# A change to a kernel

A Trainium2 kernel in Tile for eight cores. Each change is traced through the code before it is run; then its result is given, and at the end why.

## The inputs

From the reference program:

~~~python
D_MODEL = 1024
BATCH = 1
SEQ = 1024
DEPTH = 1
GLA_HEADS = 4
GLA_DK = 64
GLA_DV = 128
GLA_KEY = GLA_HEADS * GLA_DK
GLA_VAL = GLA_HEADS * GLA_DV
GLA_RANK = 16
GLA_TAU = 16.0
GLA_CHUNK = 64
SGU_HEADS = 4
SGU_CHUNK = 128
SGU_W = 512
SGU_DH = SGU_W // SGU_HEADS
CONV_GROUPS = 4
CONV_W = 512
CONV_K = 3
N_BRANCH = 3
D_FF = 2816
FFN_CONV_K = 3
EPS = 1e-6
IN_SPLITS = (GLA_KEY, GLA_KEY, GLA_VAL, GLA_VAL, GLA_RANK, SGU_W, SGU_W, CONV_W, CONV_W, CONV_W, N_BRANCH * D_MODEL)
IN_COLS = 2 * GLA_KEY + 2 * GLA_VAL + GLA_RANK + 2 * SGU_W + 3 * CONV_W + N_BRANCH * D_MODEL
kernel_name = 'hybrid_gla_sgu_shortconv_convffn'
_first_inputs = setup_float32
_narrow_inputs = setup_float32
~~~

The reference program's inputs, by name, type and shape, before any split over the cores:

~~~text
x: bfloat16 [1, 1024, 1024]
norm_mix: bfloat16 [1, 1024]
w_in: bfloat16 [1, 1024, 7184]
gla_w_alpha: bfloat16 [1, 16, 256]
gla_b_alpha: bfloat16 [1, 256]
gla_norm: bfloat16 [1, 512]
gla_w_out: bfloat16 [1, 512, 1024]
sgu_ln_g: bfloat16 [1, 512]
sgu_ln_b: bfloat16 [1, 512]
sgu_ws: bfloat16 [1, 4, 128, 128]
sgu_bs: bfloat16 [1, 4, 128]
sgu_w_out: bfloat16 [1, 512, 1024]
conv_w: bfloat16 [1, 3, 512]
conv_w_out: bfloat16 [1, 512, 1024]
w_o: bfloat16 [1, 1024, 1024]
norm_ffn: bfloat16 [1, 1024]
ffn_w_up: bfloat16 [1, 1024, 5632]
ffn_conv_w: bfloat16 [1, 3, 5632]
ffn_conv_b: bfloat16 [1, 5632]
ffn_w_down: bfloat16 [1, 2816, 1024]
norm_final: bfloat16 [1024]
~~~

## The kernel

This version passes the check below.

~~~python
import ml_dtypes
import numpy as np
import concourse.bass as bass
from concourse import mybir
from concourse.replica_groups import PhysicalAddress, get_dma_mask_from_physical, logical_to_physical_core_id
BF = mybir.dt.bfloat16
F32 = mybir.dt.float32
AF = mybir.ActivationFunctionType
ALU = mybir.AluOpType
AX = mybir.AxisListType
GROUPS = [list(range(8))]
EPS = 1e-6
DFF = 2816
XS = set("xt junk".split())
EARLY = set("""xoc wgt2 wgt1 wgt0 wvs wqk wsu wcc wcx wcb wg hT v_t gv_t a_t gjunk aT q_b k_b
k_s q_s k_e q_m kT scm mx u_b cc_b pcv t1 t2 t3 th sg vn x_b0 x_b1 x_b2""".split())
MID = set("x_g0 x_g1 x_g2 sta cs sp eb enb osq sgr".split())
LATE = set("wdn ub x_a cw cv mg sq h2 xn fj fo".split())
FC = 352
FT = (128, 128, 96)
def input_shard_spec():
    h = ("core_b", "hbm")
    return {
        "x": (None, "core_a", None),
        "gla_w_alpha": (None, None, h),
        "gla_b_alpha": (None, h),
        "gla_norm": (None, h),
        "sgu_ln_g": (None, h),
        "sgu_ln_b": (None, h),
        "sgu_ws": (None, h, None, None),
        "sgu_bs": (None, h, None),
        "conv_w": (None, None, h),
    }
def kernel(tc, ins, outs):
    nc = tc.nc
    V, S, P, T, G = nc.vector, nc.scalar, nc.gpsimd, nc.tensor, nc.sync
    x = ins["x"][0]
    w_in = ins["w_in"][0].rearrange("(k p) c -> p k c", p=128)
    out = outs[0][0]
    vpid = V.partition_id()
    vhf4 = V.snap((vpid // 4) * 4)
    vhd = V.snap(vpid % 4)
    with tc.sbuf_pool(name="sb", bufs=1) as sb, \
            tc.sbuf_pool(name="dy", bufs=1) as dy, \
            tc.psum_pool(name="pa", bufs=5) as pa, \
            tc.psum_pool(name="pb", bufs=3) as pb:
        offs = {}
        pos_x, pos_e, pos_m, pos_l = [0], [20480], [0], [0]
        def at(cnt, shape, dt, name):
            n = int(np.prod(shape[1:])) * (2 if dt == BF else 4)
            t = dy.tile(shape, dt, name=name, offset=cnt[0])
            offs[name] = cnt[0]
            cnt[0] += (n + 31) // 32 * 32
            return t
        def st(shape, dt, name):
            if name in XS:
                return at(pos_x, shape, dt, name)
            if name in EARLY:
                return at(pos_e, shape, dt, name)
            if name in MID:
                return at(pos_m, shape, dt, name)
            if name.rstrip("012345") in LATE:
                return at(pos_l, shape, dt, name)
            return sb.tile(shape, dt, name=name)
        def big(name):
            return pa.tile([128, 512], F32, name=name, tag="A")
        def sml(shape, dt, name):
            return pb.tile(shape, dt, name=name, tag="B")
        r_st = st([128, 8, 8], F32, "r_st")
        r_sm = st([128, 8, 130], BF, "r_sm")
        r_b = [st([128, 8, 64], BF, f"r_b{b}") for b in range(3)]
        r_g = [st([128, 8, 256 if b == 1 else 128], BF, f"r_g{b}") for b in range(3)]
        r_hh = [st([128, 4096], BF, f"r_hh{h}") for h in range(2)]
        r_h = [[r_hh[h][:, 2048 * q:2048 * q + 2048].rearrange("p (r f) -> p r f", r=8) for q in range(2)] for h in range(2)]
        r_a = [st([128, 8, 192], BF, f"r_a{h}") for h in range(2)]
        r_rs = [st([128, 8, 64], F32, f"r_rs{h}") for h in range(2)]
        r_o = [r_hh[0][:].rearrange("p (r f) -> p r f", r=8)]
        for g in range(2):
            r_o.append(r_hh[1][:, 2048 * g:2048 * g + 2048].rearrange("p (r f) -> p r f", r=8))
        shared = [r_st, r_sm, *r_b, *r_g, *r_hh, *r_rs, *r_a]
        scr = st([128, 4], F32, "scr")
        V.memset(scr[:], 1.0)
        ones = st([128, 128], BF, "ones")
        V.memset(ones[:], 1.0)
        eye = np.eye(128, dtype=np.float32)
        up = np.triu(np.ones((128, 128), np.float32))
        blk = up.copy()
        blk[0:64, 64:128] = 0
        cst_d = nc.inline_tensor(np.concatenate([eye, up, blk], 1).astype(ml_dtypes.bfloat16), name="cst_d")
        cst = st([128, 384], BF, "cst")
        nmx = st([128, 8], BF, "nmx")
        S.dma_start(out=cst[:], in_=cst_d[:, :])
        with nc.allow_non_contiguous_dma(reason="one column of scales"):
            S.dma_start(out=nmx[:], in_=ins["norm_mix"][0].rearrange("(k p) -> p k", p=128))
        ident, upper, cmask = cst[:, 0:128], cst[:, 128:256], cst[:, 256:384]
        S.activation(scr[:, 1:2], scr[:, 0:1], AF.Sqrt)
        wout = [st([128, 4, 1024], BF, f"wo_{b}") for b in range(3)]
        def wout_load(b, q):
            nme = ("gla_w_out", "sgu_w_out", "conv_w_out")[b]
            src = ins[nme][0].rearrange("(k p) c -> p k c", p=128)
            load(out=wout[b][:, 2 * q:2 * q + 2, :], in_=src[:, 2 * q:2 * q + 2, :])
        loads = []
        def load(**kw):
            d = G.dma_start(**kw)
            depth = 3 if len(loads) < 10 else 2
            if len(loads) >= depth:
                tc.add_manual_dep(d.ins, loads[-depth].ins.name, mybir.DependencyInfo(
                    mybir.DependencyClass.Sync, mybir.DependencyReason.DATA), reason="queue depth")
            loads.append(d)
            return d
        xt = st([128, 4, 1024], BF, "xt")
        for i in range(4):
            load(out=xt[:, i, :], in_=x[128 * i:128 * i + 128, :])
        pid = G.partition_id()
        hd = G.snap(pid % 4)
        wgt = [st([128, 8, 256], BF, f"wgt{b}") for b in range(3)]
        def wgt_load(b):
            load(out=wgt[b][:], in_=w_in[:, :, bass.ds(hd * 256 + 4112 + 1024 * b, 256)])
        def wload(name, off):
            t = st([128, 8, 128], BF, name)
            load(out=t[:], in_=w_in[:, :, bass.ds(hd * 128 + off, 128)])
            return t
        wgt_load(2)
        wvs = st([128, 8, 272], BF, "wvs")
        wqk = st([128, 8, 128], BF, "wqk")
        load(out=wvs[:, :, 0:128], in_=w_in[:, :, bass.ds(hd * 128 + 512, 128)])
        load(out=wvs[:, :, 128:256], in_=w_in[:, :, bass.ds(hd * 128 + 2064, 128)])
        load(out=wvs[:, :, 256:272], in_=w_in[:, :, 1536:1552])
        load(out=wqk[:, :, 0:64], in_=w_in[:, :, bass.ds(hd * 64, 64)])
        load(out=wqk[:, :, 64:128], in_=w_in[:, :, bass.ds(hd * 64 + 256, 64)])
        wcc = wload("wcc", 3088)
        wcx = wload("wcx", 3600)
        wcb = wload("wcb", 2576)
        wsu = wload("wsu", 1552)
        wg = wload("wg", 1024)
        xoc = st([128, 4, 256], BF, "xoc")
        load(out=xoc[:], in_=x.rearrange("(i p) c -> p i c", p=128)[:, :, bass.ds(hd * 256, 256)])
        wgt_load(1)
        wgt_load(0)
        hfm_d = nc.inline_tensor(np.repeat(np.array([0, 0, 0, 0, 1, 1, 1, 1], np.float32)[:, None], 128, 1), name="hfm_d")
        hfm = st([128, 1], F32, "hfm")
        load(out=hfm[:], in_=hfm_d[bass.ds(pid, 1), :].rearrange("a p -> p a"))
        for b in (1, 2, 0):
            for q in range(2):
                wout_load(b, q)
        wo = st([128, 8, 1024], BF, "wo")
        src = ins["w_o"][0].rearrange("(k p) c -> p k c", p=128)
        for q in range(4):
            load(out=wo[:, 2 * q:2 * q + 2, :], in_=src[:, 2 * q:2 * q + 2, :])
        gF = st([128, 512], BF, "gF")
        gQ = st([128, 256], BF, "gQ")
        pr_np = np.concatenate([np.tile(np.eye(m, dtype=np.float32), (128 // m, 128 // m)) for m in (64, 32)], 1)
        pair_d = nc.inline_tensor(pr_np, name="pair_d")
        pair = st([128, 256], F32, "pair")
        wup = st([128, 8, 704], BF, "wup")
        src = ins["ffn_w_up"][0].rearrange("(k p) c -> p k c", p=128)
        rmask = st([64, 8, 64], BF, "rmask")
        V.memset(rmask[:], 1.0)
        V.memset(rmask[:, :, 0:1], 0.0)
        ones8 = st([64, 8], F32, "ones8")
        V.memset(ones8[:], 1.0)
        mhalf = st([128, 4], F32, "mhalf")
        V.memset(mhalf[:], -0.5)
        s_e = st([128, 130], BF, "s_e")
        V.memset(s_e[64:128, 0:128], 0.0)
        with tc.collective(replica_groups=GROUPS, shared_outs=[t[:] for t in shared], sems=16) as cc, \
                tc.manual_schedule(engines={mybir.EngineType.PE, mybir.EngineType.Activation, mybir.EngineType.SP,
                                            mybir.EngineType.Pool, mybir.EngineType.DVE}):
            sems = list(cc.sems)
            def xchg(dst, src_ap, **kw):
                sem = sems.pop(0)
                inc = cc.remote_dma_broadcast_einops(dst, src_ap, remote_sem=sem, **kw)
                cc.wait_inc(sem, inc, acquire=[dst])
            kT = st([128, 4, 2, 64], BF, "kT")
            P.memset(kT[:], 0.0)
            wrm = sml([128, 512], F32, "wrm")
            for i in range(38):
                T.matmul(wrm[:, 0:128], ones[:], ones[:], start=(i == 0), stop=(i == 37))
            pm1 = st([32, 128], BF, "pm1")
            V.memset(pm1[:], 0.0)
            P.dma_start(out=pm1[8:9, :], in_=ins["gla_norm"][:, :])
            P.dma_start(out=pm1[9:10, 0:64], in_=ins["gla_b_alpha"][:, :])
            P.dma_start(out=pm1[10:13, :], in_=ins["conv_w"][0])
            wal = st([16, 64], BF, "wal")
            P.dma_start(out=wal[:], in_=ins["gla_w_alpha"][0])
            ws_t = st([128, 128], BF, "ws_t")
            P.dma_start(out=ws_t[:], in_=ins["sgu_ws"][0, 0])
            bs_t = st([1, 128], BF, "bs_t")
            P.dma_start(out=bs_t[:], in_=ins["sgu_bs"][0])
            P.dma_start(out=pm1[13:14, :], in_=ins["sgu_ln_g"][:, :])
            lnb = st([128, 128], BF, "lnb")
            P.dma_start(out=lnb[:], in_=ins["sgu_ln_b"][0].partition_broadcast(128))
            pm2 = st([32, 128], BF, "pm2")
            V.memset(pm2[:], 0.0)
            ppid = P.partition_id()
            P.dma_start(out=pm2[0:8, :], in_=ins["norm_ffn"][0].rearrange("(k p) -> k p", p=128))
            for gv in range(2):
                for j in range(3):
                    r0 = 8 + (gv * 3 + j) * 4
                    w = FT[j]
                    P.dma_start(out=pm2[r0:r0 + 3, 0:w],
                                in_=ins["ffn_conv_w"][0][:, bass.ds(ppid * FC + DFF * gv + 128 * j, w)])
                    P.dma_start(out=pm2[r0 + 3:r0 + 4, 0:w],
                                in_=ins["ffn_conv_b"][:, bass.ds(ppid * FC + DFF * gv + 128 * j, w)])
            ss = st([128, 4], F32, "ss")
            rs = st([128, 4], F32, "rs")
            junk = st([128, 1024], BF, "junk")
            hT = st([128, 8, 512], BF, "hT")
            dg = [st([128, 128], BF, f"dg{i}") for i in range(4)]
            nmf = st([128, 8], F32, "nmf")
            V.tensor_copy(nmf[:], nmx[:])
            for i in range(4):
                S.activation(junk[:], xt[:, i, :], AF.Square, accum_out=ss[:, i:i + 1])
                S.activation(rs[:, i:i + 1], ss[:, i:i + 1], AF.Sqrt, bias=EPS, scale=1.0 / 1024)
            pts = {}
            def root(i):
                V.reciprocal(rs[:, i:i + 1], rs[:, i:i + 1])
                V.tensor_scalar(dg[i][:], ident[:], rs[:, i:i + 1], None, ALU.mult)
            def xpose(i, warm):
                for q in range(2):
                    pt = pts[i, q] = big(f"pt{i}{q}")
                    for k in range(4):
                        T.matmul(pt[:, 128 * k:128 * k + 128], xt[:, i, 512 * q + 128 * k:512 * q + 128 * k + 128], dg[i][:],
                                 start=(k == 0), stop=(k == 3))
                for w in range(warm):
                    T.matmul(wrm[:, 0:128], ones[:], ones[:], start=(w == 0), stop=(w == warm - 1))
            def evac(i, q, eng):
                dst, pt = hT[:, 4 * q:4 * q + 4, 128 * i:128 * i + 128], pts[i, q]
                if eng == "V":
                    V.tensor_tensor(dst, pt[:].rearrange("p (a b) -> p a b", a=4),
                                    nmx[:, 4 * q:4 * q + 4].unsqueeze(2).to_broadcast([128, 4, 128]), ALU.mult)
                else:
                    for k in range(4):
                        S.activation(dst[:, k, :], pt[:, 128 * k:128 * k + 128], AF.Copy, scale=nmf[:, 4 * q + k:4 * q + k + 1])
            root(0)
            xpose(0, 5)
            evac(0, 0, "V")
            root(1)
            xpose(1, 5)
            evac(0, 1, "V")
            evac(1, 0, "V")
            root(2)
            xpose(2, 0)
            root(3)
            xpose(3, 0)
            evac(1, 1, "V")
            evac(2, 1, "S")
            evac(2, 0, "V")
            evac(3, 1, "S")
            evac(3, 0, "V")
            S.activation(scr[:, 2:3], scr[:, 0:1], AF.Gelu_apprx_tanh)
            def proj(name, w, lo=0, split=False, at=None):
                p = big(name)
                if split:
                    for t in range(2):
                        for k in range(8):
                            T.matmul(p[:, 256 * t:256 * t + 256], w[:, k, lo:lo + 128], hT[:, k, 256 * t:256 * t + 256],
                                     start=(t == 0 and k == 0), stop=(t == 1 and k == 7))
                    return p
                for k in range(8):
                    if at and at[0] == k:
                        at[1]()
                    T.matmul(p[:], w[:, k, lo:lo + 128], hT[:, k, :], start=(k == 0), stop=(k == 7))
                return p
            x_g = [None] * 3
            last = []
            def gates(b, mid=None):
                if b != 1:
                    x_g[b] = st([128, 8, 2, 64], BF, f"x_g{b}")
                for j in range(2):
                    p = proj(f"pg{b}{j}", wgt[b], 128 * j, split=(b == 2 and j == 0), at=mid[j] if mid else None)
                    w = S.activation(x_g[b][:, :, j, :], p[:].rearrange("p (s t) -> p s t", s=8), AF.Tanh, scale=0.5)
                last.append(w)
                xchg(r_g[b][:], x_g[b][:].rearrange("p s j t -> p s (j t)"), rearrange="R p S f -> S p R f")
            gates(2)
            pmp = sml([128, 32], BF, "pmp")
            T.transpose(pmp[:], pm1[:], ident[0:32, 0:32])
            prm = st([128, 32], F32, "prm")
            V.tensor_copy(prm[:], pmp[:])
            gnh = st([128, 1], F32, "gnh")
            V.tensor_scalar(gnh[:], prm[:, 8:9], 0.5, None, ALU.mult)
            nba = st([128, 1], F32, "nba")
            V.tensor_scalar(nba[:], prm[:, 9:10], -1.0, None, ALU.mult)
            pws = sml([128, 128], BF, "pws")
            T.transpose(pws[:], ws_t[:], ident[:])
            wsT = st([128, 128], BF, "wsT")
            V.tensor_tensor(wsT[:], pws[:], upper[:], ALU.mult)
            v_t = st([128, 4, 128], BF, "v_t")
            gv_t = st([128, 4, 128], BF, "gv_t")
            a_t = st([128, 4, 16], BF, "a_t")
            stt = st([128, 2, 4], F32, "stt")
            gjunk = st([128, 128], BF, "gjunk")
            for i in range(4):
                p = big(f"pv{i}")
                for k in range(8):
                    T.matmul(p[:, 0:272], hT[:, k, 128 * i:128 * i + 128], wvs[:, k, :], start=(k == 0), stop=(k == 7))
                V.tensor_copy(a_t[:, i, :], p[:, 256:272])
                V.tensor_copy(v_t[:, i, :], p[:, 0:128])
                S.activation(gv_t[:, i, :], p[:, 128:256], AF.Gelu_apprx_tanh, accum_out=stt[:, 0, i:i + 1])
                V.scalar_tensor_tensor(gjunk[:], gv_t[:, i, :], 1.0, gv_t[:, i, :], ALU.mult, ALU.mult,
                                       accum_out=stt[:, 1, i:i + 1])
            pr = sml([128, 128], F32, "pr")
            T.matmul(pr[:], lnb[:], wsT[:], start=True, stop=False)
            T.matmul(pr[:], ones[0:1, :], bs_t[:], start=False, stop=True)
            rmx = st([128, 128], F32, "rmx")
            V.tensor_copy(rmx[:], pr[:])
            xchg(r_st[:], stt[:].rearrange("p a b -> p (a b)"), repeat="R p f -> S p R f")
            pa_t = sml([16, 512], BF, "pa_t")
            for i in range(4):
                T.transpose(pa_t[:, 128 * i:128 * i + 128], a_t[:, i, :], ident[:])
            aT = st([16, 512], BF, "aT")
            V.tensor_copy(aT[:], pa_t[:])
            pqk = proj("pqk", wqk)
            pz = sml([64, 512], F32, "pz")
            T.matmul(pz[:], wal[:], aT[:], start=True, stop=True)
            sp = st([64, 512], F32, "sp")
            S.activation(sp[:], pz[:], AF.Softplus, bias=nba[0:64, :], scale=-1.0)
            q_b = st([64, 512], BF, "q_b")
            k_b = st([64, 512], BF, "k_b")
            V.tensor_copy(k_b[:], pqk[64:128, :])
            S.activation(q_b[:], pqk[0:64, :], AF.Copy, scale=0.125)
            S.activation(scr[:, 3:4], scr[:, 0:1], AF.Exp)
            cs = st([64, 8, 64], F32, "cs")
            V.tensor_tensor_scan(cs[:].rearrange("p a b -> p (a b)"), rmask[:].rearrange("p a b -> p (a b)"),
                                 sp[:], 0.0, ALU.mult, ALU.add)
            pcu = st([64, 9], F32, "pcu")
            V.memset(pcu[:, 0:1], 0.0)
            V.tensor_tensor_scan(pcu[:, 1:9], ones8[:], cs[:, :, 63], 0.0, ALU.mult, ALU.add)
            eb = st([64, 512], BF, "eb")
            enb = st([64, 512], BF, "enb")
            csf = cs[:].rearrange("p a b -> p (a b)")
            S.activation(enb[:], csf, AF.Exp, scale=1.0 / 16)
            dec = st([64, 8], F32, "dec")
            S.activation(dec[:], cs[:, :, 63], AF.Exp, scale=-1.0 / 16)
            S.activation(eb[:], csf, AF.Exp, scale=-1.0 / 16)
            pex = st([64, 8], F32, "pex")
            S.activation(pex[:], pcu[:, 0:8], AF.Exp, scale=-1.0 / 16)
            k_s = st([64, 8, 64], BF, "k_s")
            q_s = st([64, 8, 64], BF, "q_s")
            k_e = st([64, 8, 64], BF, "k_e")
            q_m = st([64, 8, 64], BF, "q_m")
            fl = lambda t: t[:].rearrange("p a b -> p (a b)")
            V.tensor_tensor(fl(k_s), k_b[:], enb[:], ALU.mult)
            V.tensor_tensor(k_e[:], k_s[:], dec[:].unsqueeze(2).to_broadcast([64, 8, 64]), ALU.mult)
            dez = st([64, 8], F32, "dez")
            V.memset(dez[:, 0:1], 0.0)
            V.tensor_copy(dez[:, 1:8], dec[:, 1:8])
            V.tensor_tensor(fl(q_s), q_b[:], eb[:], ALU.mult)
            dez_v = dy.tile([64, 64, 8], F32, name="dez_v", offset=offs["wvs"])
            P.tensor_copy(dez_v[:], dez[:].unsqueeze(1).to_broadcast([64, 64, 8]))
            pcc = proj("pcc", wcc)
            cc_b = st([128, 512], BF, "cc_b")
            S.activation(cc_b[:], pcc[:], AF.Copy)
            pcx = proj("pcx", wcx)
            pke = sml([128, 4, 64], BF, "pke")
            for i in range(4):
                T.transpose(pke[:, i, :], k_e[:, 2 * i:2 * i + 2, :].rearrange("p a b -> p (a b)"), ident[0:64, 0:64])
            for p in range(2):
                V.tensor_copy(kT[64 * p:64 * p + 64, :, p, :], pke[64 * p:64 * p + 64, :, :])
            psc = big("psc")
            for i in range(4):
                T.matmul(psc[:, 128 * i:128 * i + 128], k_s[:, 2 * i:2 * i + 2, :].rearrange("p a b -> p (a b)"),
                         q_s[:, 2 * i:2 * i + 2, :].rearrange("p a b -> p (a b)"), start=(i == 0), stop=(i == 3))
            pxo = sml([128, 2, 512], BF, "pxo")
            for j in range(2):
                for i in range(4):
                    T.transpose(pxo[:, j, 128 * i:128 * i + 128], xoc[:, i, 128 * j:128 * j + 128], ident[:])
            pcv = st([128, 514], BF, "pcv")
            V.memset(pcv[:, 0:2], 0.0)
            V.tensor_tensor(pcv[:, 2:514], pcx[:], cc_b[:], ALU.mult)
            lst = st([128, 8], F32, "lst")
            V.tensor_reduce(lst[:], r_st[:, bass.ds(vhf4, 4), :].rearrange("p r c -> p c r"), AX.X, ALU.add)
            lvr = st([128, 4], F32, "lvr")
            V.tensor_scalar(lst[:], lst[:], 1.0 / 512, None, ALU.mult)
            V.tensor_tensor(lvr[:], lst[:, 0:4], lst[:, 0:4], ALU.mult)
            V.tensor_tensor(lvr[:], lst[:, 4:8], lvr[:], ALU.subtract)
            V.tensor_scalar(lvr[:], lvr[:], 0.0, EPS, ALU.max, ALU.add)
            P.tensor_tensor(lvr[:], lvr[:], mhalf[:], ALU.pow)
            P.tensor_tensor(q_m[:], q_s[:], pex[:].unsqueeze(2).to_broadcast([64, 8, 64]), ALU.mult)
            t1 = st([128, 512], BF, "t1")
            t2 = st([128, 512], BF, "t2")
            t3 = st([128, 512], BF, "t3")
            S.activation(t1[:], pcv[:, 2:514], AF.Copy, scale=prm[:, 12:13])
            x_g[1] = st([128, 8, 4, 64], BF, "x_g1")
            for j in range(2):
                S.activation(x_g[1][:, :, 2 + j, :], pxo[:, j, :].rearrange("p (s t) -> p s t", s=8), AF.Copy)
            pst = [sml([64, 64, 8], F32, f"pst{g}") for g in range(2)]
            sta = st([64, 128, 8], F32, "sta")
            lnm = st([128, 4], F32, "lnm")
            for g in range(2):
                for n in range(8):
                    T.matmul(pst[g][:, :, n], kT[:, n // 2, n % 2, :], v_t[:, n // 2, 64 * g:64 * g + 64],
                             start=(n == 0), stop=(n == 7))
                V.tensor_tensor_scan(sta[:, 64 * g:64 * g + 64, :].rearrange("p v n -> p (v n)"),
                                     dez_v[:].rearrange("p v n -> p (v n)"),
                                     pst[g][:].rearrange("p v n -> p (v n)"), 0.0, ALU.mult, ALU.add)
            V.tensor_copy(s_e[0:64, 0:128], sta[:, :, 7])
            V.tensor_copy(s_e[:, 128:130], pcv[:, 512:514])
            V.scalar_tensor_tensor(lnm[:], lst[:, 0:4], -1.0, lvr[:], ALU.mult, ALU.mult)
            xchg(r_sm[:], s_e[:], repeat="R p f -> S p R f")
            s_b = st([64, 7, 128], BF, "s_b")
            S.activation(s_b[:], sta[:, :, 0:7].rearrange("p v n -> p n v"), AF.Copy)
            vn = st([128, 4, 128], BF, "vn")
            for i in range(4):
                S.activation(vn[:, i, :], gv_t[:, i, :], AF.Identity, bias=lnm[:, i:i + 1], scale=lvr[:, i:i + 1])
            pcb = proj("pcb", wcb)
            scm = st([128, 4, 128], BF, "scm")
            V.scalar_tensor_tensor(scm[:], psc[:].rearrange("p (a b) -> p a b", a=4), 3.0e38,
                                   cmask[:].unsqueeze(1).to_broadcast([128, 4, 128]), ALU.min, ALU.mult)
            V.scalar_tensor_tensor(t2[:], pcv[:, 1:513], prm[:, 11:12], t1[:], ALU.mult, ALU.add)
            V.scalar_tensor_tensor(t3[:], pcv[:, 0:512], prm[:, 10:11], t2[:], ALU.mult, ALU.add)
            x_b = [st([128, 512], BF, f"x_b{b}") for b in range(3)]
            V.tensor_tensor(x_b[2][:], pcb[:], t3[:], ALU.mult)
            cbh = st([128, 2], F32, "cbh")
            V.tensor_copy(cbh[:], pcb[:, 0:2])
            def a2a(*bs):
                sem, inc = sems.pop(0), 0
                for b in bs:
                    inc += cc.remote_dma_broadcast_einops(r_b[b][:], x_b[b][:].rearrange("p (s t) -> p s t", s=8),
                                                          remote_sem=sem, rearrange="R p S t -> S p R t")
                cc.wait_inc(sem, inc, acquire=[r_b[b][:] for b in bs])
            psu = proj("psu", wsu)
            u_b = st([128, 512], BF, "u_b")
            S.activation(u_b[:], psu[:], AF.Gelu_apprx_tanh)
            pgo = proj("pgo", wg)
            th = st([128, 512], BF, "th")
            S.activation(th[:], pgo[:], AF.Tanh, scale=0.5)
            po = big("po")
            for i in range(4):
                T.matmul(po[:, 128 * i:128 * i + 128], v_t[:, i, :], scm[:, i, :], start=(i == 0), stop=False)
            for n in range(1, 8):
                T.matmul(po[:, 64 * n:64 * n + 64], s_b[:, n - 1, :], q_s[:, n, :], start=False, stop=False)
            smb = st([64, 128], BF, "smb")
            V.tensor_scalar(smb[:].unsqueeze(1), r_sm[0:64, bass.ds(vhd, 1), 0:128], hfm[0:64, 0:1], None, ALU.mult)
            osq = st([128, 512], BF, "osq")
            hv = st([128, 2], F32, "hv")
            V.tensor_scalar(hv[:].unsqueeze(1), r_sm[:, bass.ds(vhd, 1), 128:130], hfm[:, 0:1], None, ALU.mult)
            fx = st([128, 2], F32, "fx")
            V.tensor_scalar(fx[:], hv[:], prm[:, 10:11], None, ALU.mult)
            V.scalar_tensor_tensor(fx[:, 0:1], hv[:, 1:2], prm[:, 11:12], fx[:, 0:1], ALU.mult, ALU.add)
            V.tensor_tensor(fx[:], fx[:], cbh[:], ALU.mult)
            V.tensor_tensor(x_b[2][:, 0:2], x_b[2][:, 0:2], fx[:], ALU.add)
            def carry():
                T.matmul(po[:], smb[:], fl(q_m), start=False, stop=True)
                S.activation(osq[:], po[:], AF.Square)
            carry()
            pmx = big("pmx")
            for i in range(4):
                T.matmul(pmx[:, 128 * i:128 * i + 128], vn[:, i, :], wsT[:], start=(i == 0), stop=(i == 3))
            def pos_mm():
                pos = sml([128, 4], F32, "pos")
                for i in range(4):
                    T.matmul(pos[:, i:i + 1], osq[:, 128 * i:128 * i + 128], ones[:, 0:1], start=(i == 0), stop=(i == 3))
                ov = st([128, 4], F32, "ov")
                V.tensor_scalar(ov[:], pos[:], 1.0 / 128, EPS, ALU.mult, ALU.add)
                P.tensor_tensor(ov[:], ov[:], mhalf[:], ALU.pow)
                V.scalar_tensor_tensor(sg[:], th[:], 1.0, pgo[:], ALU.add, ALU.mult)
                V.scalar_tensor_tensor(sgr[:], po[:], gnh[:, 0:1], sg[:], ALU.mult, ALU.mult)
                for i in range(4):
                    V.tensor_scalar(odg[:, i, :], ident[:], ov[:, i:i + 1], None, ALU.mult)
            mx = st([128, 4, 128], BF, "mx")
            V.scalar_tensor_tensor(mx[:], pmx[:].rearrange("p (a b) -> p a b", a=4), prm[:, 13:14],
                                   rmx[:].unsqueeze(1).to_broadcast([128, 4, 128]), ALU.mult, ALU.add)
            V.tensor_tensor(x_b[1][:], mx[:].rearrange("p a b -> p (a b)"), u_b[:], ALU.mult)
            a2a(2, 1)
            sg = st([128, 512], BF, "sg")
            odg = st([128, 4, 128], BF, "odg")
            sgr = st([128, 512], BF, "sgr")
            def mid():
                por = sml([128, 512], F32, "por")
                for i in range(4):
                    T.matmul(por[:, 128 * i:128 * i + 128], ones[:], odg[:, i, :], start=(i == 0), stop=(i == 3))
                V.tensor_tensor(x_b[0][:], por[:], sgr[:], ALU.mult)
                a2a(0)
            gates(1, ((3, pos_mm), (4, mid)))
            gates(0)
            S.activation(scr[:, 1:2], scr[:, 0:1], AF.Sqrt)
            pmp2 = sml([128, 32], BF, "pmp2")
            T.transpose(pmp2[:], pm2[:], ident[0:32, 0:32])
            prf = st([128, 32], F32, "prf")
            V.tensor_copy(prf[:], pmp2[:])
            nfb = st([128, 8], BF, "nfb")
            V.tensor_copy(nfb[:], pmp2[:, 0:8])
            py = {}
            mg = {}
            x2, h2w = [], []
            def ymm(h, b):
                p = big(f"py{h}{b}")
                for m in range(8):
                    for d in range(4):
                        T.matmul(p[:, 64 * m:64 * m + 64], wout[b][:, d, 128 * m:128 * m + 128],
                                 r_b[b][:, 4 * h + d, :], start=(m == 0 and d == 0), stop=(m == 7 and d == 3))
                py[h, b] = p
            def gmul(h, b):
                t = st([128, 512], BF, f"mg{h}{b}")
                V.scalar_tensor_tensor(t[:].rearrange("p (r f) -> p r f", r=4), r_g[b][:, 4 * h:4 * h + 4, 0:128], 1.0,
                                       py[h, b][:].rearrange("p (r f) -> p r f", r=4),
                                       ALU.add, ALU.mult)
                mg[h, b] = t
            def madd(h, a, b):
                V.tensor_tensor(mg[h, b][:], mg[h, a][:], mg[h, b][:], ALU.add)
            xn, sq = [], []
            def womm(h, at=None):
                pc = sml([128, 512], F32, f"pc{h}")
                for m in range(8):
                    if m == 4 and at:
                        at()
                    for k in range(8):
                        T.matmul(pc[:, 64 * m:64 * m + 64], wo[:, k, 128 * m:128 * m + 128],
                                 mg[h, 0][:, 64 * k:64 * k + 64], start=(m == 0 and k == 0), stop=(m == 7 and k == 7))
                x2.append(st([128, 8, 64], BF, f"x2{h}"))
                sq.append(st([128, 8, 64], BF, f"sq{h}"))
                xn.append(st([128, 8, 64], BF, f"xn{h}"))
                return pc
            def resid(h, q, pc):
                xx = x2[h][:, 4 * q:4 * q + 4]
                V.scalar_tensor_tensor(xx.rearrange("p (d j) t -> p d j t", j=2),
                                       pc[:, 256 * q:256 * q + 256].rearrange("p (d j t) -> p d j t", d=2, j=2), 0.5,
                                       r_g[1][:, 4 * h + 2 * q:4 * h + 2 * q + 2, 128:256].rearrange("p d (j t) -> p d j t", j=2),
                                       ALU.mult, ALU.add)
                V.tensor_tensor(xn[h][:, 4 * q:4 * q + 4], xx, nfb[:, 4 * q:4 * q + 4].unsqueeze(2).to_broadcast([128, 4, 64]),
                                ALU.mult)
                if h == 0:
                    xchg(r_h[0][q], xn[0][:, 4 * q:4 * q + 4].rearrange("p a b -> p (a b)"), repeat="R p f -> S p R f")
                S.activation(sq[h][:, 4 * q:4 * q + 4], xx, AF.Square)
            def normx(h):
                pn = sml([128, 64], F32, f"pn{h}")
                for k in range(8):
                    T.matmul(pn[:], ones[:], sq[h][:, k, :], start=(k == 0), stop=(k == 7))
                sd = st([128, 64], F32, f"sd{h}")
                S.activation(sd[:], pn[:], AF.Sqrt, bias=EPS, scale=1.0 / 1024)
                h2w.append(V.reciprocal(sd[:], sd[:]))
                if h == 0:
                    xchg(r_rs[h][:], sd[:], repeat="R p f -> S p R f")
                else:
                    sem = sems.pop(0)
                    dst = r_hh[1][:].rearrange("p (r f) -> p r f", r=8)
                    inc = cc.remote_dma_broadcast_einops(dst, xn[1][:].rearrange("p a b -> p (a b)"), remote_sem=sem,
                                                         repeat="R p f -> S p R f")
                    inc += cc.remote_dma_broadcast_einops(r_rs[h][:], sd[:], remote_sem=sem, repeat="R p f -> S p R f")
                    cc.wait_inc(sem, inc, acquire=[dst, r_rs[h][:]])
            src = ins["ffn_w_up"][0].rearrange("(k p) c -> p k c", p=128)
            for gv in range(2):
                d = load(out=wup[:, :, FC * gv:FC * gv + FC], in_=src[:, :, bass.ds(pid * FC + DFF * gv, FC)])
                tc.add_manual_dep(d.ins, last[2].ins.name, mybir.DependencyInfo(
                    mybir.DependencyClass.Sync, mybir.DependencyReason.DATA), reason="behind the exchange")
            load(out=pair[:], in_=pair_d[:, :])
            for q in range(4):
                load(out=gQ[32 * q:32 * q + 32, :], in_=ins["norm_final"][256 * q:256 * q + 256].partition_broadcast(32))
            for q in range(2):
                load(out=gF[64 * q:64 * q + 64, :], in_=ins["norm_final"][512 * q:512 * q + 512].partition_broadcast(64))
            ymm(0, 1)
            gmul(0, 1)
            ymm(0, 2)
            gmul(0, 2)
            madd(0, 1, 2)
            ymm(0, 0)
            gmul(0, 0)
            madd(0, 2, 0)
            ymm(1, 1)
            gmul(1, 1)
            ymm(1, 2)
            gmul(1, 2)
            madd(1, 1, 2)
            pc0 = womm(0)
            ymm(1, 0)
            resid(0, 0, pc0)
            gmul(1, 0)
            madd(1, 2, 0)
            resid(0, 1, pc0)
            pc1 = womm(1, lambda: normx(0))
            for q in range(2):
                resid(1, q, pc1)
            wdn = []
            def second():
                normx(1)
                S.activation(scr[:, 2:3], scr[:, 0:1], AF.Silu)
                wdn.extend([st([128, 8, 1024], BF, f"wdn{j}") for j in range(3)])
                src = ins["ffn_w_down"][0].rearrange("(r q) n -> q r n", q=FC)
                for q in range(4):
                    for j in range(3):
                        d = load(out=wdn[j][0:FT[j], 2 * q:2 * q + 2, :],
                                    in_=src[128 * j:128 * j + FT[j], 2 * q:2 * q + 2, :])
                        tc.add_manual_dep(d.ins, h2w[1].ins.name, mybir.DependencyInfo(
                            mybir.DependencyClass.Sync, mybir.DependencyReason.DATA), reason="behind the exchange")
            ub = [st([128, 2 + 1024], BF, f"ub{t}") for t in range(6)]
            for t in range(6):
                V.memset(ub[t][:, 0:2], 0.0)
            x_a = [st([128, 3, 512], BF, f"x_a{h}") for h in range(2)]
            V.memset(x_a[0][96:128, 2, :], 0.0)
            V.memset(x_a[1][96:128, 2, :], 0.0)
            cv = [st([128, 512], BF, f"cv{t}") for t in range(2)]
            cw = [st([128, 512], BF, f"cw{t}") for t in range(6)]
            rk = [[r_h[0][k // 4].rearrange("p r (k t) -> p k r t", k=4)[:, k % 4] for k in range(8)],
                  [r_hh[1][:].rearrange("p (r k t) -> p k r t", r=8, k=8)[:, k] for k in range(8)]]
            def up(h, j, gv):
                n, t = FT[j], gv * 3 + j
                r0 = 8 + t * 4
                p = big(f"pu{h}{t}")
                for k in range(8):
                    T.matmul(p[0:n, :].rearrange("p (r t) -> p r t", r=8), wup[:, k, FC * gv + 128 * j:FC * gv + 128 * j + n],
                             rk[h][k], start=(k == 0), stop=(k == 7))
                if h == 0 and t == 0:
                    second()
                u = ub[t][0:n, 512 * h:512 * h + 514]
                V.tensor_tensor(u[:, 2:514], p[0:n, :], r_rs[h][0:n].rearrange("p r t -> p (r t)"), ALU.mult)
                S.activation(cw[t][0:n, :], u[:, 2:514], AF.Identity, bias=prf[0:n, r0 + 3:r0 + 4],
                             scale=prf[0:n, r0 + 2:r0 + 3])
                S.activation(cv[gv][0:n, :], u[:, 1:513], AF.Copy, scale=prf[0:n, r0 + 1:r0 + 2])
            def glu(h, j, gv):
                n, t = FT[j], gv * 3 + j
                r0 = 8 + t * 4
                c = cw[t][0:n, :]
                V.scalar_tensor_tensor(c, ub[t][0:n, 512 * h:512 * h + 512], prf[0:n, r0:r0 + 1], c, ALU.mult, ALU.add)
                V.tensor_tensor(c, c, cv[gv][0:n, :], ALU.add)
                if gv == 0:
                    S.activation(c, c, AF.Silu)
                    return
                V.tensor_tensor(x_a[h][0:n, j, :], cw[j][0:n, :], c, ALU.mult)
                if j == 2:
                    if h:
                        S.activation(scr[:, 1:2], scr[:, 0:1], AF.Sqrt)
                    xchg(r_a[h][:].rearrange("p r (j t) -> p r j t", j=3),
                         x_a[h][:].rearrange("p j (s t) -> p j s t", s=8), rearrange="R p j S t -> S p R j t")
            steps = [(h, j, gv) for h in range(2) for j in range(3) for gv in range(2)]
            for i, step in enumerate(steps):
                up(*step)
                if i:
                    glu(*steps[i - 1])
            glu(*steps[-1])
            pes = []
            def down(i, r0, r1):
                h, t0, m = ((0, 0, 64), (1, 0, 32), (1, 32, 32))[i]
                c, w = 128 // m, 8 * m
                if r0 == 0:
                    pe = big(f"pe{i}")
                    pes.append(pe)
                    for k in range(w // 128):
                        for q in range(c):
                            T.matmul(pe[m * q:m * q + m, 128 * k:128 * k + 128], x2[h][:, w // 128 * q + k, t0:t0 + m], ident[:],
                                     start=(k == 0), stop=False)
                pe = pes[i]
                for r in range(r0, r1):
                    for j in range(3):
                        n = FT[j]
                        for q in range(c):
                            T.matmul(pe[m * q:m * q + m, 0:w], r_a[h][0:n, r, 64 * j + t0:64 * j + t0 + m],
                                     wdn[j][0:n, r, w * q:w * q + w], start=False, stop=(r == 7 and j == 2))
            def gather(i, fo):
                sem = sems.pop(0)
                for arm in tc.SwitchCoreId([mybir.EngineType.Pool], n=256):
                    node, rank = arm.node_id_4, arm.logical % 8
                    phys = [logical_to_physical_core_id(arm.logical - rank + r, node, trn_type="TRN2") for r in range(8)]
                    to = PhysicalAddress.from_phys(phys[0])
                    if rank:
                        cc.remote_dma(r_o[i][:, rank, :], fo, remote_sem=sem, pid=to.pnc, routing_id=to.rid,
                                      dma_engine_mask=get_dma_mask_from_physical(phys[rank], phys[0]))
                    else:
                        inc = sum(get_dma_mask_from_physical(p, phys[0]).bit_count() for p in phys[1:])
                        cc.wait_inc(sem, inc, acquire=[r_o[i][:, 1:8, :]])
            fin = []
            def final(i):
                h, t0, m = ((0, 0, 64), (1, 0, 32), (1, 32, 32))[i]
                w = 8 * m
                pe = pes[i]
                fs = st([128, 1], F32, f"fs{i}")
                fo = st([128, w], BF, f"fo{i}")
                S.activation(fo[:], pe[:, 0:w], AF.Square, accum_out=fs[:])
                pf = sml([128, 1], F32, f"pf{i}")
                T.matmul(pf[:], pair[:, 0:128] if m == 64 else pair[:, 128:256], fs[:], start=True, stop=True)
                fr = st([128, 1], F32, f"fr{i}")
                S.activation(fr[:], pf[:], AF.Sqrt, bias=EPS, scale=1.0 / 1024)
                V.reciprocal(fr[:], fr[:])
                fin.append(V.scalar_tensor_tensor(fo[:], pe[:, 0:w], fr[:, 0:1], (gF if m == 64 else gQ)[:], ALU.mult, ALU.mult))
                gather(i, fo[:])
                return fo
            def store(i, fo, eng):
                h, t0, m = ((0, 0, 64), (1, 0, 32), (1, 32, 32))[i]
                w = 8 * m
                rows = out[512 * h:512 * h + 512, :].rearrange("(r t) f -> t r f", t=64)[t0:t0 + m]
                ds = []
                for q in range(128 // m):
                    ds.append(eng[q % len(eng)].dma_start(out=rows[:, 0, w * q:w * q + w], in_=fo[m * q:m * q + m, :]))
                for q in range(128 // m):
                    ds.append(eng[q % len(eng)].dma_start(out=rows[:, 1:8, w * q:w * q + w], in_=r_o[i][m * q:m * q + m, 1:8, :]))
                return ds
            down(0, 0, 8)
            down(1, 0, 2)
            f0 = final(0)
            store(0, f0, [G])
            down(1, 2, 8)
            down(2, 0, 2)
            f1 = final(1)
            down(2, 2, 8)
            f2 = final(2)
            for d in store(1, f1, [G, S]):
                tc.add_manual_dep(d.ins, fin[2].ins.name, mybir.DependencyInfo(
                    mybir.DependencyClass.Sync, mybir.DependencyReason.DATA), reason="behind the last gather")
            store(2, f2, [G, S])
~~~

## The check

Each version is built for the chip and then run in the instruction-level simulator with its race detector on. The run must end, and the outputs must be finite and agree with the reference within bounds. A version can fail by a data race, a semaphore race, a deadlock, NaN or inf, wrong values, a read of memory that it has not written, or a refusal by the build. The simulator fills memory that was never written with NaN and refuses most reads of bytes that still belong to an earlier tile. Tile gives a tile its slot at its first write; tiles of one tag take their slots in the order in which the code first writes them, while other ready work may be reordered; a deadlock over slots is found when the kernel is built.

## Change 1, to the kernel above

~~~diff
--- before.py
+++ after.py
@@ -74,10 +74,8 @@
         r_h = [[r_hh[h][:, 2048 * q:2048 * q + 2048].rearrange("p (r f) -> p r f", r=8) for q in range(2)] for h in range(2)]
         r_a = [st([128, 8, 192], BF, f"r_a{h}") for h in range(2)]
         r_rs = [st([128, 8, 64], F32, f"r_rs{h}") for h in range(2)]
-        r_o = [r_hh[0][:].rearrange("p (r f) -> p r f", r=8)]
-        for g in range(2):
-            r_o.append(r_hh[1][:, 2048 * g:2048 * g + 2048].rearrange("p (r f) -> p r f", r=8))
-        shared = [r_st, r_sm, *r_b, *r_g, *r_hh, *r_rs, *r_a]
+        o_d = nc.dram_tensor("o_d", [2, 8, 64, 1024], BF)
+        shared = [r_st, r_sm, *r_b, *r_g, *r_hh, *r_rs, *r_a, o_d]
         scr = st([128, 4], F32, "scr")
         V.memset(scr[:], 1.0)
         ones = st([128, 128], BF, "ones")
@@ -571,13 +569,15 @@
             pc1 = womm(1, lambda: normx(0))
             for q in range(2):
                 resid(1, q, pc1)
-            wdn = []
+            wdn, fill = [], []
             def second():
                 normx(1)
                 S.activation(scr[:, 2:3], scr[:, 0:1], AF.Silu)
                 wdn.extend([st([128, 8, 1024], BF, f"wdn{j}") for j in range(3)])
                 src = ins["ffn_w_down"][0].rearrange("(r q) n -> q r n", q=FC)
                 for q in range(4):
+                    if q < 2:
+                        fill.append(load(out=o_d[q, :].rearrange("r t f -> (r t) f"), in_=x[:, :]))
                     for j in range(3):
                         d = load(out=wdn[j][0:FT[j], 2 * q:2 * q + 2, :],
                                     in_=src[128 * j:128 * j + FT[j], 2 * q:2 * q + 2, :])
@@ -616,8 +616,10 @@
                 if gv == 0:
                     S.activation(c, c, AF.Silu)
                     return
-                V.tensor_tensor(x_a[h][0:n, j, :], cw[j][0:n, :], c, ALU.mult)
+                w = V.tensor_tensor(x_a[h][0:n, j, :], cw[j][0:n, :], c, ALU.mult)
                 if j == 2:
+                    tc.add_manual_dep(w.ins, fill[h].ins.name, mybir.DependencyInfo(
+                        mybir.DependencyClass.Sync, mybir.DependencyReason.DATA), reason="gather buffer is set")
                     if h:
                         S.activation(scr[:, 1:2], scr[:, 0:1], AF.Sqrt)
                     xchg(r_a[h][:].rearrange("p r (j t) -> p r j t", j=3),
@@ -647,17 +649,18 @@
                             T.matmul(pe[m * q:m * q + m, 0:w], r_a[h][0:n, r, 64 * j + t0:64 * j + t0 + m],
                                      wdn[j][0:n, r, w * q:w * q + w], start=False, stop=(r == 7 and j == 2))
             def gather(i, fo):
+                h, t0, m = ((0, 0, 64), (1, 0, 32), (1, 32, 32))[i]
                 sem = sems.pop(0)
                 for arm in tc.SwitchCoreId([mybir.EngineType.Pool], n=256):
                     node, rank = arm.node_id_4, arm.logical % 8
                     phys = [logical_to_physical_core_id(arm.logical - rank + r, node, trn_type="TRN2") for r in range(8)]
                     to = PhysicalAddress.from_phys(phys[0])
                     if rank:
-                        cc.remote_dma(r_o[i][:, rank, :], fo, remote_sem=sem, pid=to.pnc, routing_id=to.rid,
+                        cc.remote_dma(o_d[h, rank, t0:t0 + m].rearrange("t (c f) -> c t f", f=8 * m), fo, remote_sem=sem, pid=to.pnc, routing_id=to.rid,
                                       dma_engine_mask=get_dma_mask_from_physical(phys[rank], phys[0]))
                     else:
                         inc = sum(get_dma_mask_from_physical(p, phys[0]).bit_count() for p in phys[1:])
-                        cc.wait_inc(sem, inc, acquire=[r_o[i][:, 1:8, :]])
+                        cc.wait_inc(sem, inc, acquire=[o_d[h, 1:8, t0:t0 + m]])
             fin = []
             def final(i):
                 h, t0, m = ((0, 0, 64), (1, 0, 32), (1, 32, 32))[i]
@@ -677,23 +680,19 @@
             def store(i, fo, eng):
                 h, t0, m = ((0, 0, 64), (1, 0, 32), (1, 32, 32))[i]
                 w = 8 * m
-                rows = out[512 * h:512 * h + 512, :].rearrange("(r t) f -> t r f", t=64)[t0:t0 + m]
-                ds = []
-                for q in range(128 // m):
-                    ds.append(eng[q % len(eng)].dma_start(out=rows[:, 0, w * q:w * q + w], in_=fo[m * q:m * q + m, :]))
-                for q in range(128 // m):
-                    ds.append(eng[q % len(eng)].dma_start(out=rows[:, 1:8, w * q:w * q + w], in_=r_o[i][m * q:m * q + m, 1:8, :]))
-                return ds
+                rows = out[512 * h:512 * h + 512, :].rearrange("(r t) f -> r t f", t=64)[:, t0:t0 + m]
+                return [eng.dma_start(out=rows[0].rearrange("t (c f) -> c t f", f=w), in_=fo[:]),
+                        eng.dma_start(out=rows[1:8].rearrange("r t f -> r (t f)"), in_=o_d[h, 1:8, t0:t0 + m].rearrange("r t f -> r (t f)"))]
             down(0, 0, 8)
             down(1, 0, 2)
             f0 = final(0)
-            store(0, f0, [G])
+            store(0, f0, G)
             down(1, 2, 8)
             down(2, 0, 2)
             f1 = final(1)
             down(2, 2, 8)
             f2 = final(2)
-            for d in store(1, f1, [G, S]):
+            for d in store(1, f1, S):
                 tc.add_manual_dep(d.ins, fin[2].ins.name, mybir.DependencyInfo(
                     mybir.DependencyClass.Sync, mybir.DependencyReason.DATA), reason="behind the last gather")
-            store(2, f2, [G, S])
+            store(2, f2, G)
~~~

### Trace

1. The diff, hunk by hunk.
 - Hunk 1: `r_o`, the views on `r_hh`, goes. `o_d`, DRAM [2, 8, 64, 1024] bf16, arrives and joins `shared`.
 - Hunk 2: list `fill`. Two loads on SP copy `x[:, :]` into `o_d[0]` and `o_d[1]`, ahead of the `wdn` loads of q = 0 and of q = 1.
 - Hunk 3: in `glu`, the last `x_a[h]` product (j == 2) gets a Sync dependency on `fill[h]`.
 - Hunk 4: `gather` sends to `o_d[h, rank, t0:t0+m]` and acquires `o_d[h, 1:8, t0:t0+m]`.
 - Hunk 5: `store` becomes two DMAs, one from `fo`, one DRAM to DRAM from `o_d`, on one engine each: SP, ACT, SP.

2. Names. No remaining line uses `r_o`. `shared_outs=[t[:] for t in shared]` takes `o_d[:]`; the file already indexes the other DRAM handles. `r_hh` stays the target of the h2 exchange. The new buffer is in DRAM, so no SBUF slot or offset moves. The HBM size is 2·8·64·1024·2 = 2 MiB.

3. Shapes of the fill. `x` is `ins["x"][0]`; with 1024 rows split by `core_a` it is [512, 1024], as `range(4)` blocks of 128 rows agree. `o_d[q, :]` is [8, 64, 1024], and "(r t) f" gives [512, 1024]. These match. Both are bf16: `xt` is bf16 and is loaded from `x` on SP, where a cast would not be allowed. So the HWDGE copy is a plain one.

4. Who writes `o_d` before it is read? On rank 0, rows r = 1..7 come from the seven senders. On ranks 1..7 nothing remote arrives, yet `store` also runs there and reads `o_d[h, 1:8, ...]`. Would that be unwritten NaN? `fill[0]` covers r, t, f of h = 0 entirely and `fill[1]` those of h = 1, with finite x. The read is of written bytes on every core, once it is ordered.

5. Is the fill ordered before the store on the same core? `w` for (h, 2, 1) waits for the fill's completion semaphore. `x_a[h]` is sent after it, the `r_a[h]` wait needs all sources, and `down`, `final` and `fo` follow. `store`'s first DMA needs `fo`, and the second sits behind it on the same queue, where a sequencer wait holds the later issue too. For i = 1 each store also has the dependency on `fin[2]`. The chain is closed without relying on queue completion order.

6. Can rank 0's fill overwrite a remote row that landed early? Take i = 0, sender rank 5. It sends after `fin[0]`, after `down(0, 0, 8)`, whose r loop starts at 0 and reads `r_a[0][:, 0, ...]`, the part from rank 0. Rank 0 sends that part only after its own `w`, which waits for `fill[0]`. Thus fill, then w, then exchange, then matmuls on rank 5, then the remote write.
 For i = 1 and 2, `down(1, 0, 2)` and `down(2, 0, 2)` read `r_a[1]` with r = 0, which rank 0 sends after `fill[1]`. The same chain holds for both halves. This closes the race that the fill might have opened.

7. Is `fill[h]` defined when `glu` uses it? `second()` runs in `up(0, 0, 0)`, before any `glu`. It appends at q = 0 and q = 1. At (0, 2, 1) and (1, 2, 1) the list has two entries.

8. Is there a cycle through the load queue? `load` adds a wait on `loads[-2]`. `fill[0]` waits for the first `gF` load; `fill[1]` waits for the q = 0, j = 1 `wdn` load. The `wdn` loads wait for `h2w[1]`, produced by `normx(1)`, which `second()` issues first, and for the early tiles under their offsets, last read in `gates` and before. None of these depends on `w` of h = 0 or 1. DVE may stall at `w`, but what it waits for needs only earlier DVE work. No deadlock.

9. Layout of the gather. i = 0: m = 64, f = 512, c = 2. `o_d[0, rank, 0:64]` is [64, 1024] and becomes [2, 64, 512]. `fo` is [128, 512], with partition 64·q + t holding feature block q of token t, since `pe[m*q:m*q+m]` takes columns w·q. Enumeration c, t, f is therefore the same as partition, column.
 i = 1: m = 32, f = 256, c = 4, tokens 0..31, [4, 32, 256] against [128, 256]. i = 2: tokens 32..63, the same. The counts are 65536, 32768, 32768 elements on both sides. The partition side keeps dim 0 = 128, and the DRAM side alone has the split, so the Trainium skill's SBUF page rule on partitions from dim 0 is met.
 The ranks differ, 3-D against 2-D. Whether `remote_dma` and `dma_start` pair such patterns by element count is not shown; the printed call sites mostly pair equal shapes. This stays a residual risk of a refusal.

10. Semaphore of the gather. `inc` sums the mask bits of the senders, and each send uses the same mask function toward `phys[0]`, both unchanged. Would an outer dim of 2 change how many engines count? The skill's DMA page says unused HWDGE engines' share is still posted; for a masked remote DMA the Trainium skill does not say. The builder receives the same mask, and the count expression is a function of the mask only. One semaphore per gather is popped as before, in number and in order.

11. Store layout. `rows` is [8, m, 1024] now. i = 0: `rows[0]` as "c t f" is [2, 64, 512] against `fo` [128, 512], the correct order. The second is [7, 65536] on both sides: t and f merge, as t steps 1024 and f is whole. i = 1: [7, 32768] with a gap between r, 64·1024 apart on both sides. Rows of 128 KiB exceed a descriptor but divide by powers of two, so the 65,535-descriptor limit is far away.
 Output rows are 512·h + 64·r + t, the same as before.

12. Store against remote writes on rank 0. Store i reads [h, 1:8, t0:t0+m] and gather i writes exactly these; `wait_inc(... acquire=...)` on Pool names this region, so the later read depends on it through the access history. Store 1 reads tokens 0..31 of h = 1 while gather 2 writes 32..63: disjoint bytes. Store 0 reads h = 0 alone. The region o_d[h, 0] is only filled and never read.

13. Neighbours. Stores 0 and 2 are on SP after the loads; store 1 on ACT is issued after `final(2)`'s activations, so it blocks nothing needed by `fin[2]`. Removing `r_o` also removes the need for `up`'s reads of `r_hh` to end before the gather; DRAM has no such reader.

14. Weighing. The riskiest new access is the local fill of a shared buffer against remote rows on rank 0; the dependency of `w` on `fill[h]`, followed by the all-core exchange, closes it. Left over are the unequal pattern ranks in `remote_dma` and `dma_start`, and whether a raw DRAM tensor is fully tracked; neither is shown to fail. The forecast is a pass.

Verdict before the run: it passes the check (chance of passing: 70 in 100).

### Result

The version passed the check.

## Why change 1 passed

A near version failed with a data race:

~~~text
concourse.bass_interp.WorkerRaceCondition: Worker process crashed during simulation: 1 (exit code 1)
Worker 1 raised bass_rust.RaceCondition: Multi-core race on o_d: prior op issued by core 0, current op issued by core 1 (detected on core 0)
WRITE(o_d) without proper synchronization with prior op WRITE(o_d) that updates DMAHW3_88 to 96, but this WRITE only waited on DMAHW3_88 >= 64. The prior op is SDMA packets on HWDGE queue of SP (qSPDynamicHW) engines 0,1,2,3,4,5,6,7,8,9,10,11,12,13,14,15 (#41 on engine 0).
[cut]
~~~

From that version to this one:

~~~diff
--- before.py
+++ after.py
@@ -570,5 +570,5 @@
             for q in range(2):
                 resid(1, q, pc1)
-            wdn = []
+            wdn, fill = [], []
             def second():
                 normx(1)
@@ -577,4 +577,6 @@
                 src = ins["ffn_w_down"][0].rearrange("(r q) n -> q r n", q=FC)
                 for q in range(4):
+                    if q < 2:
+                        fill.append(load(out=o_d[q, :].rearrange("r t f -> (r t) f"), in_=x[:, :]))
                     for j in range(3):
                         d = load(out=wdn[j][0:FT[j], 2 * q:2 * q + 2, :],
@@ -582,6 +584,4 @@
                         tc.add_manual_dep(d.ins, h2w[1].ins.name, mybir.DependencyInfo(
                             mybir.DependencyClass.Sync, mybir.DependencyReason.DATA), reason="behind the exchange")
-                    if q < 2:
-                        load(out=o_d[q, :].rearrange("r t f -> (r t) f"), in_=x[:, :])
             ub = [st([128, 2 + 1024], BF, f"ub{t}") for t in range(6)]
             for t in range(6):
@@ -617,6 +617,8 @@
                     S.activation(c, c, AF.Silu)
                     return
-                V.tensor_tensor(x_a[h][0:n, j, :], cw[j][0:n, :], c, ALU.mult)
+                w = V.tensor_tensor(x_a[h][0:n, j, :], cw[j][0:n, :], c, ALU.mult)
                 if j == 2:
+                    tc.add_manual_dep(w.ins, fill[h].ins.name, mybir.DependencyInfo(
+                        mybir.DependencyClass.Sync, mybir.DependencyReason.DATA), reason="gather buffer is set")
                     if h:
                         S.activation(scr[:, 1:2], scr[:, 0:1], AF.Sqrt)
~~~

The weakest place is core 0's own fill of `o_d` against rows that its peers push into the same bytes. The line that orders them is `tc.add_manual_dep(w.ins, fill[h].ins.name, ...)`. Core 0's last product into `x_a[h]` waits for the fill's full count, and `xchg(r_a[h]...)` sends `x_a[h]` only afterwards. A peer's `down` reads `r_a[h][0:n, r, ...]` for r = 0, core 0's share, before `final` forms `fo` and `gather` sends it. So every remote write follows the fill.

The near version had the same fill with no such dependency. Its message names that pair: the prior write is SDMA packets on SP's HWDGE queue, issued by core 0, bringing DMAHW3_88 to 96; the later write to `o_d` was issued by core 1, with a wait only for 64. The near version's fills also stood after the `wdn` loads of q = 0 and q = 1, and this one's stand before them. No run separates the two edits, but position alone makes no peer wait for a fill's completion.

The rule comes from the message and the code: a remote write needs a chain from the receiver's own earlier write. The Trainium skill's DMA page supplies the reason the full count matters: only the full increment means that the data has landed.

The trace in hindsight. Step 6 decided it, with step 5 giving the local order and step 12 the disjoint token ranges.

Step 10 quotes the page correctly in "unused HWDGE engines' share is still posted", and it rightly adds that this does not cover a masked remote DMA. The count rested on the unchanged mask expression. Step 12's "on Pool" names only the arm in which the call stands: by default `wait_inc` executes nothing and holds no engine. The `store` read waits through `acquire=`, as the step says.

The pass settles, for this build and simulator, the doubts of steps 9 and 14: unequal pattern ranks were accepted, and `o_d` is tracked, as the near message also shows. Nothing was run on a chip.

To carry over. When a core locally fills a buffer that peers later write remotely, follow a chain from that fill's completion, through something this core sends, to each peer's write; local order before this core's own reads does not supply it.
